# A change to a kernel

A Trainium2 kernel in raw Bass. Each change is traced through the code before it is run; then its result is given, and at the end why.

## The inputs

From the reference program:

~~~python
D_MODEL = 1024
BATCH = 1
SEQ = 512
DEPTH = 2
GRID_W = 64
CTX_LEN = 256
N_MIXERS = 2
N_ATTN_LAYERS = (DEPTH + N_MIXERS - 1) // N_MIXERS
N_RET_LAYERS = DEPTH // N_MIXERS
HEAD_DIM = 64
N_HEADS = D_MODEL // HEAD_DIM
N_KV_HEADS = N_HEADS // 4
GQA_GROUP = N_HEADS // N_KV_HEADS
WINDOW = 128
ATTN_BLOCK = 128
ATTN_PROJ = (N_HEADS + 2 * N_KV_HEADS) * HEAD_DIM
RET_HEADS = D_MODEL // 256
RET_QK_DIM = D_MODEL // RET_HEADS
RET_V_DIM = 2 * D_MODEL // RET_HEADS
RET_VWIDTH = 2 * D_MODEL
RET_CHUNK = 128
RET_PROJ = 2 * D_MODEL + 2 * RET_VWIDTH
D_FF = -(-8 * D_MODEL // (3 * 256)) * 256
ROPE_BASE = 10000.0
EPS = 1e-6
NEG_INF = -1e30
N_GROUPS = 4
GROUP_W = D_MODEL // N_GROUPS
HEADS = 4
HEAD_DIM_2 = GROUP_W // HEADS
CHUNK = 128
DIFF_QK = HEAD_DIM_2 // 2
ROT_HALF = DIFF_QK // 2
ROPE_THETA = 10000.0
Q_BLOCK = 128
D_FF_2 = 2816
G_AU, G_AV, G_BX, G_BB, G_BC, G_CF, G_DQ, G_DK, G_DV = range(9)
IN_COLS = 9 * GROUP_W
KV_COL0 = G_DK * GROUP_W
def setup_inputs(seed=0):
    out = dict(first_inputs(seed))
    for name, value in second_inputs(seed + 1).items():
        if name != "x":
            out[name + "_2"] = value
    return out
def setup_inputs(seed=0):
    import zlib
    import numpy as np
    out = dict(_drawn_inputs(seed))
    spreads = {}
    factors = {'norm1_g': 6.986,
     'norm2_g': 5.839,
     'attn_q_norm': 8.0,
     'attn_k_norm': 8.0,
     'attn_sink': 8.0,
     'ret_gn_g': 8.0,
     'norm1_g_2': 5.331,
     'norm2_g_2': 26.606,
     'gmlp_bs_2': 64.0,
     'lambda_q1_2': 41.89,
     'lambda_k1_2': 5.937,
     'lambda_q2_2': 119.643,
     'lambda_k2_2': 8.0,
     'subln_g_2': 200.0,
     'final_g_2': 23.787,
     'gmlp_ws_2': 2.704}
    for name, (base, spread) in spreads.items():
        noise = np.random.default_rng([zlib.crc32(name.encode()), seed]).standard_normal(out[name].shape)
        drawn = base * np.exp(spread * noise) if base else spread * noise
        out[name] = jnp.asarray(drawn.astype(out[name].dtype))
    for name, factor in factors.items():
        out[name] = (out[name] * factor).astype(out[name].dtype)
    return out
~~~

## The kernel

This version passes the check below. Parts that the changes do not touch are left out, as marked.

~~~python
from contextlib import ExitStack
import concourse.bass as bass
from concourse import mybir
import numpy as np
ALU = mybir.AluOpType
ACT = mybir.ActivationFunctionType
F32 = mybir.dt.float32
F32R = mybir.dt.float32r
BF16 = mybir.dt.bfloat16
AX = mybir.AxisListType.X
P = 128
D = 1024
KT = D // P
S = 512
L = 256
T = S + L
# ... lines 17 to 19 left out
FC = FT // CH
# ... lines 21 to 26 left out
ALL = ((0, S, 0), (S, T, 1))
IMG = ((0, S, 0),)
# ... lines 29 to 41 left out
    def up(self, name, event, by=1):
        h = self.handle(name)
        self.n[name] += by
        self.values[name, event] = self.n[name]
        return h, by
# ... lines 47 to 50 left out
    units, first = [], {}
    def add(key, tensor, indices, n):
        first[key] = len(units)
        units.extend((tensor, i, n) for i in indices)
    def ffn(l):
        for ch in range(CH):
# ... lines 57 to 68 left out
class Memory:
# ... lines 70 to 72 left out
        self.X = t("X", [P, KT, T])
        self.HH = t("HH", [P, KT, T], F32R)
        self.HI6 = self.top - 8 * T
        self.HL = t("HL", [P, KT, T], F32R)
# ... lines 77 to 89 left out
        self.ONE = t("ONE", [P, P])
# ... lines 91 to 94 left out
        self.PS = [ctx.enter_context(nc.psum_tensor(f"PS{b}", [P, 1024], F32)) for b in range(4)]
# ... lines 96 to 114 left out
    def first_ada(self):
        self.AR0 = []
        for i, at in enumerate(FIRST_ADA):
            self.top = at
            self.AR0.append(self.tile(f"AR0{i}", [P, 4, 512]))
        self.top = FIRST_ADA[1] + 4 * 2048
        self.EV0 = self.tile("EV0", [P, 512])
    def feed_forward(self):
        t = self.tile
        self.WK = [t(f"WK{i}", [P, T]) for i in range(3)]
# ... lines 125 to 128 left out
        self.CB = t("CB", [P, 2, D])
# ... lines 130 to 133 left out
        self.NORM = []
# ... lines 135 to 140 stand in the diff
        self.aK = t("aK", [P, 4, 2, T], F32R)
# ... lines 142 to 166 left out
        self.rQH = t("rQH", [P, 2, S], F32R)
        self.rQL = t("rQL", [P, 2, S], F32R)
        self.rKH = t("rKH", [P, 2, T], F32R)
        self.rKL = t("rKL", [P, 2, T], F32R)
# ... lines 171 to 175 left out
        self.rVT = [t(f"rVT{i}", [P, S]) for i in range(2)]
        self.rST = [t(f"rST{i}", [P, S]) for i in range(2)]
# ... lines 178 to 181 left out
        self.rON = t("rON", [P, P])
# ... lines 183 to 186 left out
        self.rSQ = t("rSQ", [P, 4, S])
# ... lines 188 to 191 left out
        self.rDS = t("rDS", [P, NU])[:, :]
        self.rTMP = t("rTMP", [P, NU])[:, :]
    def mixers(self):
        t = self.tile
        Z = self.top
# ... lines 197 to 227 left out
        for i, at in enumerate((Z + 8 * T, Z + 24 * T, self.HI6)):
            self.top = at
            self.CN.append(t(f"CN{i + 1}", [P, 2, S]))
def bank(ps, m):
    return ps[m // 2][:, 512 * (m % 2):512 * (m % 2) + 512]
# ... lines 233 to 235 left out
    return ALL if l in (0, 2) else IMG
def groups(tag):
    if tag in ("1b", "3b", "final"):
        return (0, L, 0), (L, S, 0)
    return ALL if tag != "2a" else ALL[::-1]
def tail_tiles(tag):
    return {"1b": ((4, 5), (6, 7)), "2a": ((), (7,)), "0a": ((), ())}.get(tag, ((6,), (7,)))
# ... lines 243 to 248 stand in the diff
    return M.NORM[tag in ("1a", "2a", "3a", "final")]
def mean_place(ps, tag):
    return ps[0] if tag in ("1a", "2a", "3a") else ps[2]
QK = (8, 9, 0, 1, 2, 3, 4, 5, 6, 7)
# ... lines 253 to 258 stand in the diff
LAG = 3
# ... lines 260 to 274 left out
    for at, k in enumerate(tiles):
# ... lines 276 to 283 left out
    at, v = {}, 0
    for ch in range(CH):
# ... lines 286 to 293 left out
def tensor_program(PE, M, on, FIRST):
    PS, HH, HL, WH, WL = M.PS, M.HH, M.HL, M.WH, M.WL
    def product(u, dst, src, nk, segs, after=None, ready=None, between=None):
# ... lines 297 to 310 left out
    def product_tiles(u, dst, tiles, segs):
        for k in tiles:
            for i, (w, h) in enumerate(((WH, HH), (WH, HL), (WL, HH))):
                for a, b, _ in segs:
                    mm = PE.matmul(dst[:, a:b], w[u % 2][:, k * P:(k + 1) * P], h[:, k, a:b],
                                   start=(k == 0 and i == 0), stop=(k == KT - 1 and i == 2))
        if k == KT - 1:
# ... lines 318 to 324 stand in the diff
                    for k in range(k0, k1):
                        between(g, v, k)
                        if v == 0:
                            PE.wait_ge(*on("h_lo", (tag, g, k)))
# ... lines 329 to 333 left out
    def product_tail(u, src, nk, tag, after):
        hi, lo = src
        for g, (a, b, _) in enumerate(groups(tag)):
            for v in range(2):
# ... lines 338 to 344 left out
                                       start=(k == 0 and i == 0), stop=(k == nk - 1 and i == 2))
# ... lines 346 to 362 stand in the diff
            PE.wait_ge(*on("w_lo", u + v))
# ... lines 364 to 374 left out
    def product_rows(u, nk, k0, width, tiles, dst, first, last, ready=None, paired=False, event=None, between=None, done=True):
        PE.wait_ge(*on("w_lo", u))
        for at in range(nk * len(tiles)):
# ... lines 378 to 391 left out
        for half in range(2):
# ... lines 393 to 422 left out
    def feed_forward(l):
        segs = segments(l)
        gate = "gate_taken" if l < 2 else "gate_taken_conv"
        for ch in range(CH):
            up, down = FIRST["up", l, ch], FIRST["down", l, ch]
            for j in range(FC):
                jj = ch * FC + j
# ... lines 430 to 439 left out
                product(up + 2 * j + 1, PS[1], (HH, HL), KT, segs, free[1])
            for m in range(KT if ch == 0 or l == 1 else KT - 2):
# ... lines 442 to 455 stand in the diff
        def square_sum(p):
# ... lines 457 to 467 left out
        for p in range(2, 10):
            last = p - 1 if p > 2 else 0
# ... lines 470 to 474 left out
        for half in range(2):
# ... lines 476 to 479 left out
        for step in range(HEADS + LAG + 2):
# ... lines 481 to 507 left out
            if i >= 0 and i % 2 == 0:
# ... lines 509 to 515 left out
                tiles = keys(b)
# ... lines 517 to 522 left out
    def retention():
        for h in range(4):
# ... lines 525 to 535 stand in the diff
            product(u + 5, bank(PS, 3), (HH, HL), KT, IMG)
            PE.wait_ge(*on("rK_lo", (h, 1)))
# ... lines 538 to 562 left out
            def variance():
# ... lines 564 to 573 stand in the diff
                    PE.wait_ge(*on("r_gated", (h, n)))
# ... lines 575 to 583 left out
        for g, (a, b, _) in enumerate(groups("1b")):
            for half in range(2):
# ... lines 586 to 595 left out
                mm.then_inc(*(on.up("product", w) if g else on.up("tail", ("1b", half))))
    def mixers(l):
        segs = segments(l)
        n, nt = segs[-1][1], segs[-1][1] // P
# ... lines 600 to 606 stand in the diff
                product_rows(u + v, 4, 4 * v, L, tiles, place, v == 0, v == 1, ("h_lo", f"{l}a", g), True, None,
# ... lines 608 to 735 left out
def scalar_program(AC, M, on, FIRST, UNITS):
    PS, X, HH, MOD = M.PS, M.X, M.HH, M.MOD
    COPY, SQUARE, IDENT, EXP = ACT.Copy, ACT.Square, ACT.Identity, ACT.Exp
    def refill(u):
        if u >= len(UNITS):
            return
        n = UNITS[u][2]
        AC.wait_ge(*on(f"load{u % 2}", u))
        if u > 1:
            AC.wait_ge(*on("product", u - 2))
        AC.activation(M.WH[u % 2][:, 0:n], M.WR[u % 2][:, 0:n], COPY).then_inc(*on.up("w_hi", u))
# ... lines 747 to 751 left out
    def rsqrt(tag, dst, var, tmp, ready):
        AC.wait_ge(*on(*ready))
        AC.activation(dst, var, ACT.Abs_reciprocal_sqrt, bias=M.EPSC[:, 0:1]).then_inc(*on.up("rsqrt", tag))
        AC.wait_ge(*on("rsqrt", tag))
        AC.activation(tmp, dst, SQUARE, scale=0.5 ** 0.5).then_inc(*on.up("rsqrt_half", tag))
    def square(tag, k, n):
        AC.activation(M.WK[k % 2][:, 0:n], X[:, k, 0:n], SQUARE).then_inc(*on.up("squared", (tag, k)))
    def squares(tag, n, tiles):
        for k in tiles:
            if k > 1:
                AC.wait_ge(*on("square_summed", (tag, k - 2)))
            square(tag, k, n)
    def first_norm():
        AC.wait_ge(*on("step", ("scl", 0, 1)))
        for k in range(KT):
# ... lines 767 to 772 left out
# ... lines 773 to 780 stand in the diff
        rsqrt((tag, g), RI[:, a:b], mean_place(PS, tag)[:, a:b], RS[:, a:b], ("mean_square", (tag, g)))
    def high(tag, l, which, g, tiles):
        a, b, j = groups(tag)[g]
        for k in tiles:
            AC.wait_ge(*on("h_scaled", (tag, g, k)))
            AC.activation(HH[:, k, a:b], norm_tiles(M, tag)[2][(KT * g + k) % 5][:, 0:b - a], IDENT,
                          bias=MOD[:, l, 24 * which + k, j:j + 1]).then_inc(*on.up("h_hi", (tag, g, k)))
    def norm(tag, l, which, made, c):
        first, second = tail_tiles(tag)
        for v, tiles in enumerate((first, second)):
# ... lines 791 to 801 left out
        for k in second:
            AC.wait_ge(*on(*made(1, 1)))
            tail_square(tag, k, 1)
# ... lines 805 to 815 stand in the diff
        root("2a", 1)
        high("2a", 2, 0, 1, range(KT))
# ... lines 818 to 823 left out
    def project(l, tag, n):
        u = FIRST["out", l]
        for m in range(KT - 2):
            refill(u + m + 2)
            AC.wait_ge(*on("x_out", (l, m)))
            if m > 1:
                AC.wait_ge(*on("square_summed", (tag, m - 2)))
# ... lines 831 to 841 stand in the diff
                jj, u = ch * FC + j, up + 2 * j
                refill(u + 2)
                AC.wait_ge(*on("product", u))
                if jj:
                    AC.wait_ge(*on("up_taken", (l, jj - 1)))
                if l < 2:
                    AC.activation(SG[:, 0:n], PS[0][:, 0:n], ACT.Silu).then_inc(*on.up("gate_taken", (l, jj)))
                else:
# ... lines 850 to 855 stand in the diff
            for m in range(KT if ch == 0 else KT - 1 if tag == "2a" else KT - 2):
# ... lines 857 to 867 stand in the diff
            src = M.aQ[:, 6 + half, :]
            AC.wait_ge(*on("rope", 8 + half))
# ... lines 870 to 912 left out
        for step in range(HEADS + LAG + 4):
# ... lines 914 to 931 left out
            if i >= 0 and i % 2 == 0:
                b, t = i // 16, i % 16 // 2
                if t % 4 == 3:
                    AC.wait_ge(*on("a_values", i // 2))
# ... lines 936 to 956 stand in the diff
                AC.activation(M.rG[:, e, :], bank(PS, 1 + 2 * e), ACT.Silu).then_inc(*on.up("r_gate", (h, e)))
# ... lines 958 to 975 left out
            for m in range(6):
                AC.wait_ge(*on("r_decayed", (h, m)))
                AC.activation(M.rAH[:, m, :], M.rST[m % 2][:, :], COPY).then_inc(*on.up("rA_hi", (h, m)))
            refill(u + 12)
            AC.wait_ge(*on("product", u + 10))
            AC.activation(M.rG[:, 2, :], bank(PS, 0), ACT.Silu).then_inc(*on.up("r_gate", (h, 2)))
# ... lines 982 to 996 stand in the diff
                        if k > 1:
                            AC.wait_ge(*on("square_summed", ("1b", k - 2)))
                        square("1b", k, S)
    def mixers(l):
        segs = segments(l)
# ... lines 1002 to 1009 stand in the diff
        AC.wait_ge(*on("av_gelu", (l, nt // 2 - 1)))
        for q, t in enumerate((T1, T2)):
            mm = nt // 2
            AC.activation(t[:, 0:mm * L], flat(M.AV, q * mm, (q + 1) * mm), SQUARE).then_inc(*on.up("av_squared", (l, q)))
        rsqrt(("av", l), M.MS[1][:, 0:4 * nt], M.MS[0][:, 0:4 * nt], M.MS[2][:, 0:4 * nt], ("av_mean", l))
        def z_copy(p):
# ... lines 1016 to 1018 left out
            dst, w = (Z[:, z, 0:n], n) if z < 12 else (M.DK[:, z - 12, :], T)
# ... lines 1020 to 1037 left out
        def high(t, zt):
            AC.wait_ge(*on("product", u + 17))
            AC.wait_ge(*(on("sconv", (l, t - 2)) if t > 1 else on("mix_gated", (l, 0))))
            AC.activation(HH[:, t, 0:n], Z[:, zt, 0:n], COPY).then_inc(*on.up("mix_hi", (l, t)))
# ... lines 1042 to 1103 left out
    AC.activation(M.LT[0], M.LT[1], EXP, scale=-1.0).then_inc(*on.up("decay_exp", 0))
# ... lines 1105 to 1119 left out
    norm("1a", 1, 0, lambda v, g: ("x_down", (0, 1, KT - 2 + v, g)), FIRST["ret"])
# ... lines 1121 to 1127 stand in the diff
        AC.wait_ge(*on("mix_lo", (l, 7)))
# ... lines 1129 to 1134 left out
def vector_program(VE, M, on, FIRST, UNITS):
    PS, X, HH, HL, MOD, SCL = M.PS, M.X, M.HH, M.HL, M.MOD, M.SCL
    def refill(u):
        if u >= len(UNITS):
            return
        n = UNITS[u][2]
        VE.wait_ge(*on("w_hi", u))
        VE.tensor_tensor(M.WL[u % 2][:, 0:n], M.WR[u % 2][:, 0:n], M.WH[u % 2][:, 0:n].bitcast(F32),
                         ALU.subtract).then_inc(*on.up("w_lo", u))
# ... lines 1144 to 1154 left out
        for which in range(2):
# ... lines 1156 to 1176 left out
    def newton(tag, dst, var, tmp):
        VE.wait_ge(*on("rsqrt_half", tag))
        step(VE.scalar_tensor_tensor(tmp, var, EPS, tmp, ALU.add, ALU.mult), ("newton", tag))
        VE.scalar_tensor_tensor(dst, tmp, 1.5, dst, ALU.subtract, ALU.mult, reverse0=True).then_inc(*on.up("rms", tag))
        VE.wait_ge(*on("rms", tag))
    def first_norm():
        newton("0a", M.RI[:, 0:T], PS[2][:, 0:T], M.RS[:, 0:T])
        def scaled(k):
            if k > 4:
                VE.wait_ge(*on("h_lo", ("0a", 0, k - 5)))
            VE.tensor_tensor(M.TT[k % 5][:, :], X[:, k, :], M.RI[:, :], ALU.mult).then_inc(*on.up("h_scaled", ("0a", 0, k)))
# ... lines 1188 to 1199 left out
    def root(tag, g):
        a, b, _ = groups(tag)[g]
        RI, RS, _ = norm_tiles(M, tag)
        newton((tag, g), RI[:, a:b], mean_place(PS, tag)[:, a:b], RS[:, a:b])
    def scaled(tag, l, which, g, k):
        a, b, j = groups(tag)[g]
        RI, _, TT = norm_tiles(M, tag)
        at = KT * g + k
        if at > 4:
            VE.wait_ge(*on("h_lo", (tag, (at - 5) // KT, (at - 5) % KT)))
        VE.scalar_tensor_tensor(TT[at % 5][:, 0:b - a], X[:, k, a:b], SCL[:, l, which, k, j:j + 1], RI[:, a:b],
                                ALU.mult, ALU.mult).then_inc(*on.up("h_scaled", (tag, g, k)))
    def low(tag, l, which, g, k):
        a, b, j = groups(tag)[g]
        VE.wait_ge(*on("h_hi", (tag, g, k)))
        VE.scalar_tensor_tensor(HL[:, k, a:b], norm_tiles(M, tag)[2][(KT * g + k) % 5][:, 0:b - a],
                                MOD[:, l, 24 * which + k, j:j + 1], HH[:, k, a:b].bitcast(F32),
                                ALU.add, ALU.subtract).then_inc(*on.up("h_lo", (tag, g, k)))
    def norm(tag, l, which, update, c):
        at = (tag, l, which)
        update(0, 0)
        update(1, 0)
        root(tag, 0)
# ... lines 1223 to 1236 stand in the diff
        root(tag, 1)
        scaled(*at, 0, 7)
        low(*at, 0, 6)
# ... lines 1240 to 1259 stand in the diff
            for k in tiles:
                VE.scalar_tensor_tensor(X[:, k, a:b], X[:, k, a:b], M.FG[:, k:k + 1], norm_tiles(M, "final")[0][:, a:b], ALU.mult,
                                        ALU.mult).then_inc(*on.up("final", (k, g)))
        update = down_tail(3, "final")
# ... lines 1264 to 1272 left out
    def down(l, ch, m, segs, src):
        VE.wait_ge(*on("product", FIRST["down", l, ch] + m))
        for a, b, j in segs:
            i = VE.scalar_tensor_tensor(X[:, m, a:b], src[:, a:b], MOD[:, l, 40 + m, j:j + 1], X[:, m, a:b], ALU.mult, ALU.add)
        i.then_inc(*on.up("x_down", (l, ch, m)))
    def down_tail(l, tag):
        def update(v, g):
            a, b, j = groups(tag)[g]
            m = KT - 2 + v
            VE.wait_ge(*(on("product", FIRST["down", l, 1] + m) if g else on("tail", (tag, v))))
            VE.scalar_tensor_tensor(X[:, m, a:b], tail_place(PS, tag, v, g), MOD[:, l, 40 + m, j:j + 1], X[:, m, a:b],
                                    ALU.mult, ALU.add).then_inc(*on.up("x_down", (l, 1, m, g)))
        return update
    def out_tail(l):
        def update(v, g):
            a, b, j = groups(f"{l}b")[g]
            n = KT - 2 + v
            VE.wait_ge(*(on("product", FIRST["out", l] + n) if g else on("tail", (f"{l}b", v))))
            VE.scalar_tensor_tensor(X[:, n, a:b], tail_place(PS, f"{l}b", v, g), MOD[:, l, 16 + n, j:j + 1], X[:, n, a:b],
                                    ALU.mult, ALU.add).then_inc(*on.up("x_out", (l, n, g)))
# ... lines 1293 to 1310 left out
    def feed_forward(l, ada):
        segs = segments(l)
# ... lines 1313 to 1320 stand in the diff
                jj, u = ch * FC + j, up + 2 * j
                refill(u + 2)
                if l > 1:
# ... lines 1324 to 1327 left out
                    step(i, ("conv", l, jj))
                    for a, b, _ in segs:
# ... lines 1330 to 1335 stand in the diff
                VE.wait_ge(*on("gate_silu" if l > 1 else "gate_taken", (l, jj)))
                if jj:
                    VE.wait_ge(*on("d_lo", (l, ch, j - 1) if j else (l, ch - 1, FC - 1)))
                VE.tensor_tensor(HF[:, 0:n], SG[:, 0:n], PS[1][:, 0:n], ALU.mult).then_inc(*on.up("up_taken", (l, jj)))
                VE.wait_ge(*on("d_hi", (l, jj)))
                VE.tensor_tensor(M.DL[:, j, 0:n], HF[:, 0:n], M.DH[:, j, 0:n].bitcast(F32),
                                 ALU.subtract).then_inc(*on.up("d_lo", (l, ch, j)))
                if ada is not None:
                    ada_tiles(ada, slots["up", ch, j][1:])
# ... lines 1345 to 1350 stand in the diff
                    ada_bias(ada)
# ... lines 1352 to 1380 left out
            VE.tensor_tensor(dst, raw[:, 0:S], M.aT2[:, :], ALU.add).then_inc(*on.up("rope", n))
# ... lines 1382 to 1400 left out
        for at in range(HEADS + LAG + 5):
# ... lines 1402 to 1429 left out
    def retention():
        T1, T2, DC, TMP, DS = M.rVT[0][:, :], M.rVT[1][:, :], M.rDC[:, :], M.rTMP, M.rDS
        def rope(h, what, pa, pb, hi, lo):
            e = (h, what)
            step(VE.tensor_tensor(T1, pa, M.rCOS[:, :], ALU.mult), ("r1", e))
            step(VE.tensor_tensor(T2, pb, M.rSIN[:, :], ALU.mult), ("r2", e))
            VE.tensor_tensor(M.rST[0][:, :], T1, T2, ALU.subtract).then_inc(*on.up("r_half", (h, what, 0)))
            VE.wait_ge(*on("r_half", (h, what, 0)))
            step(VE.tensor_tensor(T1, pa, M.rSIN[:, :], ALU.mult), ("r4", e))
            VE.tensor_tensor(T2, pb, M.rCOS[:, :], ALU.mult).then_inc(*on.up("r_rope", e))
            VE.wait_ge(*on("r_rope", e))
            VE.tensor_tensor(M.rST[1][:, :], T1, T2, ALU.add).then_inc(*on.up("r_half", (h, what, 1)))
            for a in range(2):
# ... lines 1443 to 1461 stand in the diff
            VE.wait_ge(*on("rK_lo0", (h, 1)))
            rope(h, 0, bank(PS, 0), bank(PS, 2), M.rQH, M.rQL)
# ... lines 1464 to 1483 left out
            def low(m):
                VE.wait_ge(*on("rA_hi", (h, m)))
                VE.tensor_tensor(M.rAL[:, m, :], M.rST[m % 2][:, :], M.rAH[:, m, :].bitcast(F32),
                                 ALU.subtract).then_inc(*on.up("rA_lo", (h, m)))
# ... lines 1488 to 1508 left out
                VE.tensor_tensor(M.rO[:, e, :], bank(PS, RS_BANKS[e]), M.rG[:, e, :], ALU.mult).then_inc(*on.up("r_gated", (h, e)))
            SQ = M.rSQ
            for e in range(4):
                VE.wait_ge(*on("r_squared", (h, e)))
                if e:
                    i = VE.tensor_tensor(SQ[:, 0, :], SQ[:, 0, :], SQ[:, e, :], ALU.add)
                    i.then_inc(*(on.up("r_square_sum", h) if e == 3 else on.up("step", ("r_sum", h, e))))
                    if e < 3:
# ... lines 1517 to 1523 stand in the diff
                    if e == 3:
                        gated(3)
                    VE.wait_ge(*on("r_gated", (h, e)))
                    VE.scalar_tensor_tensor(M.rO[:, e, :], M.rO[:, e, :], M.rGG[:, h * 4 + e:h * 4 + e + 1], M.rVT[0][:, :],
                                            ALU.mult, ALU.mult).then_inc(*on.up("y", (h, e)))
                if e > 0:
# ... lines 1530 to 1552 stand in the diff
            VE.wait_ge(*on("av_squared", (l, q)))
# ... lines 1554 to 1568 left out
        def rope(t):
            q, rt, before = Z[:, 10 + t, 0:S] if t < 2 else M.DK[:, t - 2, 0:S], RT[:, :], {1: 0, 2: 1, 3: 2}.get(t)
            VE.wait_ge(*on("z_copied", (l, 10 + t)))
            if before is not None:
                VE.wait_ge(*on("roped", (l, before)))
            step(VE.stream_shuffle(rt, q, [i ^ 8 for i in range(32)]), ("rope_swapped", l, t))
            VE.tensor_tensor(q, q, M.mCOS[:, :], ALU.mult)
            step(VE.tensor_tensor(rt, rt, M.mSIN[:, :], ALU.mult), ("rope_sin", l, t))
            VE.tensor_tensor(q, q, rt, ALU.add).then_inc(*on.up("roped", (l, t)))
# ... lines 1578 to 1620 left out
        def low(k, a, b, src, event):
            VE.wait_ge(*on("mix_hi", event))
            VE.tensor_tensor(HL[:, k, a:b], src, HH[:, k, a:b].bitcast(F32), ALU.subtract).then_inc(*on.up("mix_lo", event))
# ... lines 1624 to 1637 left out
        for at in range(6 * pace + 7):
# ... lines 1639 to 1700 left out
    norm("1a", 1, 0, down_tail(0, "1a"), FIRST["ret"])
# ... lines 1702 to 1708 stand in the diff
        norm(f"{l}b", l, 1, out_tail(l), FIRST["up", l, 0])
# ... lines 1710 to 1713 left out
def pool_program(PO, M, on, dram):
# ... lines 1715 to 1722 stand in the diff
            PO.wait_ge(*on("squared", event))
            PO.wait_ge(*on("square_summed", done))
            PO.tensor_tensor(WK[2][:, a:b], WK[2][:, a:b], WK[k % 2][:, a:b], ALU.add).then_inc(*on.up("square_summed", event))
            done = event
    def modulation(l):
        PO.dma_start(flat(M.CB, 0, 2), dram["cb"][min(l // 2, 1)]).then_inc(*on.up("cb_load", l, 16))
        for v in range(NV):
# ... lines 1730 to 1735 stand in the diff
            w, n = len(keys(i // 16)) * P, i % 16
            if i > 3:
                PO.wait_ge(*on("a_transposed", i - 4))
# ... lines 1739 to 1744 left out
    PO.wait_ge(*on("d_lo", (0, 1, FC - 1)))
    squares("1a", T)
# ... lines 1747 to 1754 stand in the diff
        squares(f"{l}b", segs[-1][1])
# ... lines 1756 to 1759 left out
def sync_program(SP, M, on, FIRST, UNITS, dram, out):
# ... lines 1761 to 1767 left out
    def ada(l, nb, half, buf, after=None):
# ... lines 1769 to 1776 left out
        for ch in range(CH):
# ... lines 1778 to 1789 left out
    for half in range(2):
# ... lines 1791 to 1793 left out
        for half in range(2):
# ... lines 1795 to 1819 left out
    SP.wait_ge(*on("product", FIRST["down", 0, 1] + KT - 1))
    SP.wait_ge(*on("ada_taken", (1, NV - 1)))
# ... lines 1822 to 1834 stand in the diff
    for l in (2, 3):
        SP.wait_ge(*on("product", FIRST["down", l - 1, 1] + KT - 1))
        SP.wait_ge(*on("ada_taken", (l, NV - 1)))
# ... lines 1838 to 1865 left out
    half = dim // 4
# ... lines 1867 to 1872 left out
def layout(x):
# ... lines 1874 to 1895 left out
    cb = np.stack([np.stack([a["c"][0], a["c_ctx"]], 0), np.stack([a["c_2"][0], a["c_ctx_2"]], 0)], 0)
    d["cb"] = np.broadcast_to(cb.reshape(2, 1, 2 * D), (2, P, 2 * D))
    def units(w, kt):
        n = w.shape[1] // P
        return w.reshape(kt, P, n, P).transpose(2, 1, 0, 3).reshape(n, P, kt * P)
# ... lines 1901 to 1913 left out
    for b in range(4):
        key = b * P - P + n
        mask.append(np.where((n >= r) & (n - r <= 2 * P) & (key >= 0) & (key < S), 0.0, -1e31))
    d["mask"] = np.stack(mask, 1).reshape(P, -1).astype(f)
# ... lines 1918 to 1929 stand in the diff
    d["wret"] = np.concatenate(parts + [wi[0:1], wi[FT:FT + 1]], 0)
# ... lines 1931 to 1972 left out
        dram = {k: nc.dram_tensor(f"in_{k}", s, F32, kind="ExternalInput").ap() for k, s in shapes.items()}
        out = nc.dram_tensor("out_x", (KT, P, S), F32, kind="ExternalOutput").ap()
        units, first = plan_units()
# ... lines 1976 to 1993 left out
~~~

## The check

Each version is built for the chip and then run in the instruction-level simulator with its race detector on. The run must end, and the outputs must be finite and agree with the reference within bounds. A version can fail by a data race, a semaphore race, a deadlock, NaN or inf, wrong values, a read of memory that it has not written, or a refusal by the build. The simulator fills memory that was never written with NaN and refuses most reads of bytes that still belong to an earlier tile.

## Change 1, to the kernel above

~~~diff
--- before.py
+++ after.py
@@ -135,6 +135,8 @@
         for i, at in enumerate((4 * FC * T + 2048, 2 * 4 * FC * T)):
             self.top = top + at
             self.NORM.append((t(f"nRI{i}", [P, T]), t(f"nRS{i}", [P, T]), [t(f"nTT{i}{k}", [P, S]) for k in range(5)]))
+            if i == 0:
+                self.SQ4 = [t(f"nSQ{k}", [P, S]) for k in range(4)]
     def attention(self):
         t = self.tile
         self.aQ = t("aQ", [P, 8, T])
@@ -243,6 +245,10 @@
 def tail_place(ps, tag, v, g):
     a, b, _ = groups(tag)[g]
     return ps[v][:, 512 * g:512 * g + b - a]
+def alone(tag):
+    return 4 if tag == "1b" else KT - 1
+def square_place(M, tag, k):
+    return M.SQ4[k - 4] if tag == "1b" else M.WK[k % 2]
 def piece(tag, k, g):
     return (tag, k, g) if k in sum(tail_tiles(tag), ()) else (tag, k)
 def norm_tiles(M, tag):
@@ -253,6 +259,8 @@
 V_PLACES = (0, 1, 2)
 def v_place(ps, m):
     return bank(ps, V_PLACES[m // 2])[:, L * (m % 2):L * (m % 2) + L]
+def ret_out(u, h):
+    return u + 12 + 2 * (h < 3)
 RV_BANKS = (4, 5, 6, 7, 0, 2)
 RS_BANKS = (1, 3, 4, 5, 6, 7)
 HEADS = 6 * 16
@@ -318,7 +326,7 @@
             mm.then_inc(*on.up("product", u))
     def product_groups(u, dst, tag, between):
         for g, (a, b, _) in enumerate(groups(tag)):
-            for k0, k1 in ((0, KT // 2), (KT // 2, KT)) if g == 0 else ((0, KT),):
+            for k0, k1 in ((0, 2), *((k, k + 1) for k in range(2, KT))) if g == 0 else ((0, KT),):
                 for v in range(2):
                     if g == 0 and k0 == 0:
                         PE.wait_ge(*on("w_lo", u + v))
@@ -346,17 +354,25 @@
                 mm.then_inc(*(on.up("product", u + v) if g else on.up("tail", (tag, v))))
     def mean_part(tag, g, i):
         a, b, _ = groups(tag)[g]
-        PE.wait_ge(*(on("squared", piece(tag, KT - 1, g)) if i else on("square_summed", piece(tag, KT - 2, g))))
-        mm = PE.matmul(mean_place(PS, tag)[:, a:b], M.ONE[:, :], M.WK[(2, 1)[i]][:, a:b], start=(i == 0), stop=(i == 1))
-        if i == 1:
+        left = KT - alone(tag)
+        PE.wait_ge(*(on("squared", (tag, alone(tag) + i - 1, g)) if i else on("square_summed", piece(tag, alone(tag) - 1, g))))
+        t = square_place(M, tag, alone(tag) + i - 1)[:, a:b] if i else M.WK[2][:, a:b]
+        mm = PE.matmul(mean_place(PS, tag)[:, a:b], M.ONE[:, :], t, start=(i == 0), stop=(i == left))
+        if i == left:
             mm.then_inc(*on.up("mean_square", (tag, g)))
     def beside_tail(tag, g, v, k):
-        if g == 1 and v == 0 and k in (2, 5):
-            mean_part(tag, 0, k // 5)
+        if g == 1 and v == 0 and k in (2, 4):
+            left = KT - alone(tag)
+            last = len(tail_tiles(tag)[1])
+            for i in range(left - last + 1) if k == 2 else range(left - last + 1, left + 1):
+                mean_part(tag, 0, i)
     def beside_head(tag):
         def between(g, v, k):
             if g == 0 and v == 0 and k in (2, 3):
-                mean_part(tag, 1, k - 2)
+                left = KT - alone(tag)
+                last = len(tail_tiles(tag)[1])
+                for i in range(left - last + 1) if k == 2 else range(left - last + 1, left + 1):
+                    mean_part(tag, 1, i)
         return between
     def product_pair(u, dst, segs, ready, between=None):
         for v in range(2):
@@ -442,14 +458,15 @@
                 after = (None, ("up_taken", (l, (ch + 1) * FC - 1)), (gate, (l, (ch + 1) * FC - 1)))[m] if m < 3 else \
                     ("x_down", (l, ch, m - 2))
                 product(down + m, PS[m % 2 if m else 2], (M.DH, M.DL), FC, segs, after, ("d_lo", l, ch) if m == 0 else None,
-                        context_mean if ch and m == KT - 1 else None)
+                        context_mean if ch and m == 1 else None)
         if l != 1:
             product_tail(down + KT - 2, (M.DH, M.DL), FC, {0: "1a", 2: "3a", 3: "final"}[l],
                          [("x_down", (l, 1, m)) for m in (KT - 4, KT - 3)])
     def context_mean(k):
-        if k == 7:
-            for i in range(2):
-                mean_part("2a", 0, i)
+        if k == 5:
+            PE.wait_ge(*on("context_squared", 0))
+            PE.matmul(mean_place(PS, "2a")[:, S:T], M.ONE[:, :], M.WK[2][:, S:T], start=True, stop=True).then_inc(
+                *on.up("mean_square", ("2a", 0)))
     def attention():
         u = FIRST["qkv"]
         buf = (flat(M.aV, 0, 8).rearrange("p (a n) -> p a n", a=4), M.aAR)
@@ -525,11 +542,7 @@
             u = FIRST["ret"] + 16 * h
             out = lambda n: ("r_out", (h - 1, n)) if h else None
             if h == 0:
-                product_groups(u, PS[2:4], "1a", beside_head("1a"))
-            else:
-                PE.wait_ge(*on("r_gated", (h - 1, 3)))
-                product(u, PS[2], (HH, HL), KT, ALL)
-                product(u + 1, PS[3], (HH, HL), KT, ALL)
+                product_groups(u, (PS[3], PS[2]), "1a", beside_head("1a"))
             product(u + 2, bank(PS, 0), (HH, HL), KT, IMG, out(2))
             product(u + 3, bank(PS, 2), (HH, HL), KT, IMG, out(3))
             product(u + 4, bank(PS, 1), (HH, HL), KT, IMG)
@@ -564,10 +577,14 @@
                 if h == 0:
                     PE.wait_ge(*on("step", "rON"))
                 PE.wait_ge(*on("r_square_sum", h))
-                PE.matmul(bank(PS, 6), M.rON[:, :], M.rSQ[:, 0, :], start=True, stop=True).then_inc(*on.up("r_var", h))
-            product(u + 11, bank(PS, 2), (HH, HL), KT, IMG, ("rV_raw", (h, 5)), None, lambda k: variance() if k == 5 else None)
+                PE.wait_ge(*on("r_gated", (h, 0)))
+                PE.matmul(bank(PS, 1), M.rON[:, :], M.rSQ[:, 0, :], start=True, stop=True).then_inc(*on.up("r_var", h))
+            product(u + 11, bank(PS, 2), (HH, HL), KT, IMG, ("rV_raw", (h, 5)), None, lambda k: variance() if k == 4 else None)
+            if h < 3:
+                product(u + 12, PS[3], (HH, HL), KT, ALL)
+                product(u + 13, PS[2], (HH, HL), KT, ALL, ("r_gated", (h, 3)))
             for n in range(4 if h < 3 else 2):
-                half, w = n % 2, u + 12 + n
+                half, w = n % 2, ret_out(u, h) + n
                 PE.wait_ge(*on("w_lo", w))
                 PE.wait_ge(*(on("r_out", (h, n - 2)) if n > 1 else on("r_gate", (h, 2 + n))))
                 if n < 2:
@@ -600,7 +617,7 @@
         u = FIRST["zin", l]
         place = lambda m: row_place(PS, m)
         def image_mean(at):
-            if at in (4, 6):
+            if at in (3, 6):
                 mean_part(f"{l}a", 1, at // 6)
         for g, tiles in enumerate((range(4, 6), range(4)) if l == 2 else (range(4),)):
             for v in range(2):
@@ -773,8 +790,9 @@
             AC.activation(HH[:, k, :], t[:, :], COPY).then_inc(*on.up("h_hi", ("0a", 0, k)))
     def tail_square(tag, k, g):
         a, b, _ = groups(tag)[g]
-        AC.wait_ge(*on("square_summed", piece(tag, k - 2, g)))
-        AC.activation(M.WK[k % 2][:, a:b], X[:, k, a:b], SQUARE).then_inc(*on.up("squared", (tag, k, g)))
+        if tag != "1b":
+            AC.wait_ge(*on("square_summed", piece(tag, k - 2, g)))
+        AC.activation(square_place(M, tag, k)[:, a:b], X[:, k, a:b], SQUARE).then_inc(*on.up("squared", (tag, k, g)))
     def root(tag, g):
         a, b, _ = groups(tag)[g]
         RI, RS, _ = norm_tiles(M, tag)
@@ -805,11 +823,13 @@
         high(tag, l, which, 0, range(2, 5))
         root(tag, 1)
         high(tag, l, which, 0, range(5, KT))
-        high(tag, l, which, 1, range(KT))
-    def norm_context_first(c):
-        tail_square("2a", KT - 1, 0)
-        root("2a", 0)
-        high("2a", 2, 0, 0, range(KT))
+        if tag == "3a":
+            refill(c + 2)
+        high(tag, l, which, 1, range(4))
+        if tag == "3a":
+            refill(c + 3)
+        high(tag, l, which, 1, range(4, KT))
+    def norm_image(c):
         refill(c + 1)
         AC.wait_ge(*on("x_down", (1, 1, KT - 1)))
         tail_square("2a", KT - 1, 1)
@@ -831,11 +851,7 @@
             square(tag, m, n)
     def feed_forward(l, ada, tag):
         n = segments(l)[-1][1]
-        ns = T if tag == "2a" else n
         SG, HF = M.WK[0], M.WK[1]
-        if ada is not None:
-            AC.wait_ge(*on("cb_load", ada))
-            AC.activation(M.CB[:, :, :], M.CB[:, :, :], ACT.Silu).then_inc(*on.up("cb", ada))
         for ch in range(CH):
             up, down = FIRST["up", l, ch], FIRST["down", l, ch]
             for j in range(FC):
@@ -850,6 +866,9 @@
                     AC.activation(SG[:, 0:n], PS[0][:, 0:n], COPY, scale=M.CW[:, l - 2, jj, 1:2]).then_inc(*on.up("conv_mid", (l, jj)))
                     AC.wait_ge(*on("gate_taken_conv", (l, jj)))
                     AC.activation(SG[:, 0:n], SG[:, 0:n], ACT.Silu).then_inc(*on.up("gate_silu", (l, jj)))
+                if jj == 0 and ada is not None:
+                    AC.wait_ge(*on("cb_load", ada))
+                    AC.activation(M.CB[:, :, :], M.CB[:, :, :], ACT.Silu).then_inc(*on.up("cb", ada))
                 refill(u + 3)
                 AC.wait_ge(*on("up_taken", (l, jj)))
                 AC.activation(M.DH[:, j, 0:n], HF[:, 0:n], COPY).then_inc(*on.up("d_hi", (l, jj)))
@@ -857,11 +876,13 @@
                 refill(down + m + 2)
                 if ch == CH - 1:
                     AC.wait_ge(*on("x_down", (l, ch, m)))
-                    if tag == "2a" and m == 0:
-                        AC.wait_ge(*on("x_load", 1))
                     if m > 1:
                         AC.wait_ge(*on("square_summed", (tag, m - 2)))
-                    square(tag, m, ns)
+                    square(tag, m, n)
+                    if tag == "2a" and m in (2, 3):
+                        if m == 2:
+                            root("2a", 0)
+                        high("2a", 2, 0, 0, range(4 * m - 8, 4 * m - 4))
     def attention():
         u = FIRST["qkv"]
         def key_high(half):
@@ -936,21 +957,24 @@
                     AC.activation(HH[:, t - 3:t + 1, b * P:(b + 1) * P], bank(PS, 6 + t // 4).rearrange(
                         "p (a b) -> p a b", b=P), COPY).then_inc(*on.up("o_hi", (b, t // 4)))
     def retention():
+        def high(h, what, a, dst):
+            AC.wait_ge(*on("r_half", (h, what, a)))
+            AC.activation(dst[:, a, 0:S], M.rST[a][:, :], COPY).then_inc(*on.up("r_hi", (h, what, a)))
+        def keys_high(h):
+            for a in range(2):
+                AC.activation(M.rKH[:, a, S:T], PS[3 - a][:, S:T], COPY).then_inc(*on.up("rK_ctx", (h, a)))
+            for a in range(2):
+                high(h, 1, a, M.rKH)
         for h in range(4):
             u = FIRST["ret"] + 16 * h
-            def high(what, a, dst):
-                AC.wait_ge(*on("r_half", (h, what, a)))
-                AC.activation(dst[:, a, 0:S], M.rST[a][:, :], COPY).then_inc(*on.up("r_hi", (h, what, a)))
-            refill(u + 2)
-            refill(u + 3)
-            for a in range(2):
-                AC.activation(M.rKH[:, a, S:T], PS[2 + a][:, S:T], COPY).then_inc(*on.up("rK_ctx", (h, a)))
-            for a in range(2):
-                high(1, a, M.rKH)
+            if h == 0:
+                refill(u + 2)
+                refill(u + 3)
+                keys_high(0)
             refill(u + 4)
             refill(u + 5)
             for a in range(2):
-                high(0, a, M.rQH)
+                high(h, 0, a, M.rQH)
             for e in range(2):
                 refill(u + 6 + e)
                 AC.wait_ge(*on("product", u + 4 + e))
@@ -982,15 +1006,19 @@
             for e in range(4):
                 AC.wait_ge(*on("r_values", (h, e)))
                 AC.activation(M.rSQ[:, e, :], bank(PS, RS_BANKS[e]), SQUARE).then_inc(*on.up("r_squared", (h, e)))
-            rsqrt(("r", h), M.rVT[0][:, :], bank(PS, 6), M.rVT[1][:, :], ("r_var", h))
+            rsqrt(("r", h), M.rVT[0][:, :], bank(PS, 1), M.rVT[1][:, :], ("r_var", h))
             refill(u + 13)
             AC.wait_ge(*on("product", u + 11))
             AC.activation(M.rG[:, 3, :], bank(PS, 2), ACT.Silu).then_inc(*on.up("r_gate", (h, 3)))
             for e in range(4):
                 AC.wait_ge(*on("y", (h, e)))
                 AC.activation(M.rYH[:, e, :], M.rO[:, e, :], COPY).then_inc(*on.up("y_hi", (h, e)))
+            if h < 3:
+                refill(u + 14)
+                refill(u + 15)
+                keys_high(h + 1)
             for n in range(4 if h < 3 else 2):
-                refill(u + 14 + n)
+                refill(ret_out(u, h) + 2 + n)
                 if h == 3:
                     AC.wait_ge(*on("r_out", (3, n)))
                     for k in (2 * n, 2 * n + 1):
@@ -1002,8 +1030,9 @@
         n, nt = segs[-1][1], segs[-1][1] // P
         u = FIRST["zin", l]
         Z, T1, T2, GELU = M.Z, M.mT1, M.mT2, ACT.Gelu_apprx_tanh
-        for v in range(2):
-            refill(u + 2 + v)
+        if l == 2:
+            for v in range(2):
+                refill(u + 2 + v)
         AC.wait_ge(*on("product", u + 1))
         for i in range(nt // 2):
             AC.activation(flat(M.AV, 2 * i, 2 * i + 2), bank(PS, 4 + i), GELU).then_inc(*on.up("av_gelu", (l, i)))
@@ -1121,7 +1150,7 @@
     retention()
     norm("1b", 1, 1, lambda v, g: ("r_out", (3, 2 + v, g)), FIRST["up", 1, 0])
     feed_forward(1, 2, "2a")
-    norm_context_first(FIRST["zin", 2])
+    norm_image(FIRST["zin", 2])
     for l in (2, 3):
         n = segments(l)[-1][1]
         mixers(l)
@@ -1223,14 +1252,14 @@
         scaled(*at, 0, 0)
         update(0, 1)
         scaled(*at, 0, 1)
+        refill(c)
         low(*at, 0, 0)
-        refill(c)
         scaled(*at, 0, 2)
+        update(1, 1)
         low(*at, 0, 1)
-        update(1, 1)
+        refill(c + 1)
         scaled(*at, 0, 3)
         low(*at, 0, 2)
-        refill(c + 1)
         for k in range(4, 7):
             scaled(*at, 0, k)
             low(*at, 0, k - 1)
@@ -1240,20 +1269,22 @@
         scaled(*at, 1, 0)
         low(*at, 0, 7)
         for k in range(1, KT):
+            if tag == "3a" and k in (1, 5):
+                refill(c + 2 + k // 5)
             scaled(*at, 1, k)
             low(*at, 1, k - 1)
         low(*at, 1, 7)
-    def norm_context_first(c):
-        for g in range(2):
-            if g == 1:
-                down(1, 1, KT - 1, IMG, PS[1])
-                refill(c + 1)
-            root("2a", g)
-            for k in range(KT + 1):
-                if k < KT:
-                    scaled("2a", 2, 0, g, k)
-                if k:
-                    low("2a", 2, 0, g, k - 1)
+    def norm_part(tag, l, which, g, tiles):
+        for k in range(len(tiles) + 1):
+            if k < len(tiles):
+                scaled(tag, l, which, g, tiles[k])
+            if k:
+                low(tag, l, which, g, tiles[k - 1])
+    def norm_image(c):
+        down(1, 1, KT - 1, IMG, PS[1])
+        refill(c + 1)
+        root("2a", 1)
+        norm_part("2a", 2, 0, 1, range(KT))
     def last_norm():
         def scale(g, tiles):
             a, b, _ = groups("final")[g]
@@ -1313,8 +1344,6 @@
         n = segs[-1][1]
         SG, HF = M.WK[0], M.WK[1]
         slots = ada_slots()
-        if ada is not None:
-            VE.wait_ge(*on("cb", ada))
         for ch in range(CH):
             up, first = FIRST["up", l, ch], FIRST["down", l, ch]
             for j in range(FC):
@@ -1330,6 +1359,8 @@
                         i = VE.scalar_tensor_tensor(SG[:, a:b - 1], PS[0][:, a + 1:b], cw[:, 2:3], SG[:, a:b - 1], ALU.mult, ALU.add)
                     i.then_inc(*on.up("gate_taken_conv", (l, jj)))
                 if ada is not None:
+                    if jj == 0:
+                        VE.wait_ge(*on("cb", ada))
                     ada_tiles(ada, slots["up", ch, j][:1])
                 refill(u + 3)
                 VE.wait_ge(*on("product", u + 1))
@@ -1345,6 +1376,10 @@
             for m in range(KT if ch == 0 else KT - 1 if l == 1 else KT - 2):
                 down(l, ch, m, segs, PS[m % 2 if m else 2])
                 refill(first + m + 2)
+                if l == 1 and ch == 1 and m in (2, 3):
+                    if m == 2:
+                        root("2a", 0)
+                    norm_part("2a", 2, 0, 0, range(4 * m - 8, 4 * m - 4))
                 if ada is not None:
                     ada_tiles(ada, slots.get(("down", ch, m), ()))
                 if ada is not None and ch == CH - 1 and m == 0:
@@ -1443,19 +1478,21 @@
                 VE.wait_ge(*on("r_hi", (h, what, a)))
                 VE.tensor_tensor(lo[:, a, 0:S], M.rST[a][:, :], hi[:, a, 0:S].bitcast(F32), ALU.subtract).then_inc(
                     *on.up("rK_lo0" if what else "rQ_lo", (h, a)))
+        def keys_turned(h, last):
+            VE.wait_ge(*on("product", last))
+            rope(h, 1, PS[3][:, 0:S], PS[2][:, 0:S], M.rKH, M.rKL)
+            for a in range(2):
+                VE.wait_ge(*on("rK_ctx", (h, a)))
+                VE.tensor_tensor(M.rKL[:, a, S:T], PS[3 - a][:, S:T], M.rKH[:, a, S:T].bitcast(F32),
+                                 ALU.subtract).then_inc(*on.up("rK_lo", (h, a)))
         for h in range(4):
             u = FIRST["ret"] + 16 * h
-            refill(u + 2)
-            refill(u + 3)
             if h == 0:
+                refill(u + 2)
+                refill(u + 3)
                 VE.wait_ge(*on("table", "retention"))
                 VE.memset(M.rON[:, :], 1.0 / 512).then_inc(*on.up("step", "rON"))
-            VE.wait_ge(*on("product", u + 1))
-            rope(h, 1, PS[2][:, 0:S], PS[3][:, 0:S], M.rKH, M.rKL)
-            for a in range(2):
-                VE.wait_ge(*on("rK_ctx", (h, a)))
-                VE.tensor_tensor(M.rKL[:, a, S:T], PS[2 + a][:, S:T], M.rKH[:, a, S:T].bitcast(F32),
-                                 ALU.subtract).then_inc(*on.up("rK_lo", (h, a)))
+                keys_turned(0, u + 1)
             refill(u + 4)
             refill(u + 5)
             VE.wait_ge(*on("product", u + 3))
@@ -1517,7 +1554,7 @@
                         VE.wait_ge(*on("step", ("r_sum", h, e)))
                 if e < 3:
                     gated(e)
-            newton(("r", h), M.rVT[0][:, :], bank(PS, 6), M.rVT[1][:, :])
+            newton(("r", h), M.rVT[0][:, :], bank(PS, 1), M.rVT[1][:, :])
             refill(u + 13)
             for e in range(5):
                 if e < 4:
@@ -1530,23 +1567,29 @@
                     VE.wait_ge(*on("y_hi", (h, e - 1)))
                     VE.tensor_tensor(M.rYL[:, e - 1, :], M.rO[:, e - 1, :], M.rYH[:, e - 1, :].bitcast(F32),
                                      ALU.subtract).then_inc(*on.up("y_lo", (h, e - 1)))
+            o = ret_out(u, h)
+            if h < 3:
+                refill(u + 14)
+                refill(u + 15)
+                keys_turned(h + 1, u + 13)
             for n in range(4 if h < 3 else 2):
                 half = n % 2
-                VE.wait_ge(*on("product", u + 12 + n))
+                VE.wait_ge(*on("product", o + n))
                 for v in range(2):
                     f = 2 * n + v
                     i = VE.scalar_tensor_tensor(X[:, f, 0:S], PS[half][:, 512 * v:512 * v + 512], MOD[:, 1, 16 + f, 0:1],
                                                 X[:, f, 0:S], ALU.mult, ALU.add)
                 i.then_inc(*on.up("r_out", (h, n)))
-                refill(u + 14 + n)
+                refill(o + 2 + n)
     def mixers(l):
         segs = segments(l)
         n, nt = segs[-1][1], segs[-1][1] // P
         u = FIRST["zin", l]
         lam0 = 0.8 - 0.6 * float(np.exp(-0.3 * (l - 2)))
         Z, T1, T2, RT, AV, LAM, LQ = M.Z, M.mT1, M.mT2, M.mRT, M.AV, M.LAM, M.LQ
-        for v in range(2):
-            refill(u + 2 + v)
+        if l == 2:
+            for v in range(2):
+                refill(u + 2 + v)
         g = 4 * nt
         for q, t in enumerate((T1, T2)):
             mm = nt // 2
@@ -1702,7 +1745,7 @@
     retention()
     norm("1b", 1, 1, retention_tail, FIRST["up", 1, 0])
     feed_forward(1, 2)
-    norm_context_first(FIRST["zin", 2])
+    norm_image(FIRST["zin", 2])
     for l in (2, 3):
         mixers(l)
         project(l, segments(l))
@@ -1715,8 +1758,8 @@
     X, WK = M.X, M.WK
     def squares(tag, n):
         PO.memset(WK[2][:, 0:n], 0.0).then_inc(*on.up("square_summed", (tag, -1)))
-        tail = [k for k in sum(tail_tiles(tag), ()) if k < KT - 1]
-        pieces = [((tag, k), 0, n, k) for k in range(KT - 1 - len(tail))]
+        tail = [k for k in sum(tail_tiles(tag), ()) if k < alone(tag)]
+        pieces = [((tag, k), 0, n, k) for k in range(alone(tag) - len(tail))]
         pieces += [((tag, k, g), a, b, k) for g, (a, b, _) in enumerate(groups(tag)) for k in tail]
         done = (tag, -1)
         for event, a, b, k in pieces:
@@ -1730,6 +1773,18 @@
             if v > 2:
                 PO.wait_ge(*on("ada_taken", (l, v - 3)))
             PO.dma_start(M.AT[v % 3][:, :], dram["adat"][l - 1, v]).then_inc(*on.up(f"mod_load{v % 3}", (l, v), 16))
+    def context_squares():
+        SUM = WK[2][:, S:T]
+        PO.wait_ge(*on("x_load", 1))
+        PO.tensor_tensor(SUM, X[:, 0, S:T], X[:, 0, S:T], ALU.mult).then_inc(*on.up("context_step", 0))
+        for k in range(1, KT):
+            t = WK[k % 2][:, S:T]
+            if k > 2:
+                PO.wait_ge(*on("context_step", (k - 2, 1)))
+            PO.tensor_tensor(t, X[:, k, S:T], X[:, k, S:T], ALU.mult).then_inc(*on.up("context_step", (k, 0)))
+            PO.wait_ge(*on("context_step", (k, 0)))
+            i = PO.tensor_tensor(SUM, SUM, t, ALU.add)
+            i.then_inc(*(on.up("context_step", (k, 1)) if k < KT - 1 else on.up("context_squared", 0)))
     def attention():
         PO.wait_ge(*on("aSK", 0))
         for i in range(HEADS):
@@ -1747,8 +1802,9 @@
     PO.wait_ge(*on("y_lo", (3, 3)))
     squares("1b", S)
     modulation(2)
+    context_squares()
     PO.wait_ge(*on("d_lo", (1, 1, FC - 1)))
-    squares("2a", T)
+    squares("2a", S)
     for l in (2, 3):
         segs = segments(l)
         PO.wait_ge(*on("mix_lo", (l, 7)))
@@ -1822,13 +1878,14 @@
     table("retention", ((M.rCOS[:, :], dram["cos256"]), (M.rSIN[:, :], dram["sin256"]), (M.rGG[:, :], dram["gngain"])))
     u = FIRST["ret"]
     for h in range(4):
-        if h:
-            SP.wait_ge(*on("r_out", (h - 1, 3)))
-        if h == 1:
-            SP.wait_ge(*on("h_lo", ("1a", 1, KT - 1)))
-            SP.dma_start(M.X[:, :, S:T], dram["xc2"].rearrange("p (k t) -> p k t", k=KT)).then_inc(*on.up("x_load", 1, 16))
-        SP.dma_start(M.rDS, dram["dist"]).then_inc(*on.up("r_dist_load", h, 16))
         for n in range(16):
+            if n == 2 * (h > 0):
+                if h:
+                    SP.wait_ge(*on("r_out", (h - 1, 3)))
+                if h == 1:
+                    SP.wait_ge(*on("h_lo", ("1a", 1, KT - 1)))
+                    SP.dma_start(M.X[:, :, S:T], dram["xc2"].rearrange("p (k t) -> p k t", k=KT)).then_inc(*on.up("x_load", 1, 16))
+                SP.dma_start(M.rDS, dram["dist"]).then_inc(*on.up("r_dist_load", h, 16))
             load(u + 16 * h + n + 2)
     SP.wait_ge(*on("r_out", (3, 3, 1)))
     feed_forward(1)
@@ -1918,12 +1975,14 @@
     w, wo = a["ret_w_qkvg"][0], a["ret_w_o"][0]
     pair = np.concatenate([np.arange(64), np.arange(128, 192), np.arange(64, 128), np.arange(192, 256)])
     parts = []
+    parts.append(units(w[:, D + pair], KT))
     for h in range(4):
-        parts.append(units(w[:, D + 256 * h + pair], KT))
         parts.append(units(w[:, 256 * h + pair], KT))
         parts.append(units(w[:, 4 * D + 512 * h:4 * D + 512 * h + 256], KT))
         parts.append(w[:, 2 * D + 512 * h:2 * D + 512 * (h + 1)].reshape(4, 2, P, 512).transpose(0, 2, 1, 3).reshape(4, P, UNIT))
         parts.append(units(w[:, 4 * D + 512 * h + 256:4 * D + 512 * (h + 1)], KT))
+        if h < 3:
+            parts.append(units(w[:, D + 256 * (h + 1) + pair], KT))
         u = wo[512 * h:512 * (h + 1)].reshape(4, P, 4, 2, P).transpose(2, 1, 3, 0, 4)
         parts.append(u.reshape(4, P, UNIT))
     wi = units(a["ffn_w_in"][1], KT)
~~~

### Trace

1. Hunks in the diff's order.
- Memory: `SQ4`, four [P, S] tiles after `NORM[0]`.
- Helpers: `alone`, `square_place`, `ret_out`.
- PE `product_groups`: group 0 is cut into (0,2), then single k.
- PE `mean_part`, `beside_tail`, `beside_head`: `1b` sums four squares by matmul.
- PE `feed_forward`: `context_mean` moves from m == KT - 1 to m == 1, and now waits on the new semaphore `context_squared`.
- PE `retention`: the next head's keys are computed early into PS[3]/PS[2]; variance moves from bank 6 to bank 1.
- PE `image_mean`: (3, 6) in place of (4, 6).
- AC: `tail_square`, `norm` (two `3a` refills), `norm_image`, the CB Silu moved to jj == 0, context normalised at m = 2, 3, keys early, `rsqrt` from bank 1.
- VE: mirrors of those.
- PO: `squares` stops at `alone`; new `context_squares`.
- SP: the h > 0 waits and `x_load` move to n == 2.
- Host: key units reordered in `wret`.

2. `SQ4` placement. D_FF = ceil(8192/768) * 256 = 2816, so 22 tiles; with two chunks, FC = 11 and 4*FC*T = 33792. `NORM[0]` starts at 35840 and takes 3072 + 3072 + 5*2048 = 16384, ending at 52224. `SQ4` ends at 60416, and `NORM[1]` starts at 67584. These do not overlap. Which retention tiles share 52224..60416 stands in lines left out.

3. `mean_part` for `1b`: alone = 4, left = 4. i = 0 reads WK[2] after `square_summed` ("1b", 3); i = 1..4 read SQ4[0..3] after `squared` ("1b", 4..7, g). With last = 2, k == 2 does i = 0, 1, 2 and the later call does 3, 4. For the other tags left = 1 and last = 1, giving i = 0, then i = 1 on WK[1], the same as before. PO's tail filter `k < alone(tag)` leaves pieces 0..3 for `1b`, so the sum holds exactly tiles 0..3. This closes.

4. `product_groups`: does the finer cut let `between` overwrite a mean that VE still reads? `between(g, v, k)` at k = 2 runs after the (0,2) piece, which waited `h_lo` for k = 0 and 1. VE's `root(tag, 0)` precedes `low(*at, 0, 0)`, so the group-0 mean has been consumed. For the split into v = 0, 1, the two destinations are different banks. Closed by the `h_lo` wait at k = 1.

5. VE `norm`: `refill(c)` now precedes `low(0, 0)`. It waits `w_hi` c, for which AC needs `product` c - 2, which comes from the preceding PE tail. VE has already issued `scaled` 0 and 1. `refill(c + 1)` follows `update(1, 1)` and `low(0, 1)`. No printed line makes AC need a later VE instruction; AC's exact placement is in lines left out.

6. `context_mean`, followed by hand. The PE call is:
`product(down + m, PS[m % 2 if m else 2], (M.DH, M.DL), FC, segs, after, ..., context_mean if ch and m == 1 else None)`
The loop around it is `for m in range(KT if ch == 0 or l == 1 else KT - 2)`. Formerly the condition was m == KT - 1 = 7. With ch = 1 and l != 1 the range is 0..5, so 7 occurred only for l = 1. Does m == 1 keep that restriction? For l = 0, ch = 1, m takes 0, 1, 2, 3, 4, 5, so m == 1 is met. The same happens for l = 2 and l = 3. Nothing in the condition names l.

7. What layer 0 then executes. `product` runs over nk = FC = 11, so k reaches 5 (the old test was at k == 7, in the same loop). At k == 5:
`PE.wait_ge(*on("context_squared", 0))`
The only increment of that semaphore is in PO's `context_squares`, at k = KT - 1: `on.up("context_squared", 0)`. It is incremented once in the program.

8. When PO gets there. PO's order is `PO.wait_ge(*on("d_lo", (0, 1, FC - 1)))`, `squares("1a", T)`, later `PO.wait_ge(*on("y_lo", (3, 3)))`, `squares("1b", S)`, `modulation(2)`, `context_squares()`. `y_lo` (3, 3) is VE's low half of retention head 3, after `r_gated`, whose sums are PE matmuls of `retention()`. `context_squares` itself waits `x_load` 1, which SP issues at h == 1 after `r_out` (0, 3) and `h_lo` ("1a", 1, 7).

9. The cycle: PE in layer 0's down product (unit `down` + 1, chunk 1) waits for `context_squared`; PO cannot give it before `y_lo` (3, 3); that needs PE matmuls placed after layer 0's feed-forward in PE's own stream. Could another engine free PE? No other printed line raises `context_squared`, and the engine's stream is in program order with the wait in it. Could layer 0 skip the function? `{0: "1a", 2: "3a", 3: "final"}[l]` and `FIRST["down", 0, 1]` show layer 0 uses it. The stall holds on every schedule.

10. Does something fail earlier? Before that point layer 0 differs by the `beside_tail` index (4 for 5), VE's refill order and the CB Silu. The Silu on AC waits `cb_load` after the first gate and before `refill(u + 3)`; VE waits `cb` after issuing its own `refill(u + 2)`, and AC's path to `cb` needs only `product` u and the load. No cycle, and CB is read by VE only after the wait.

11. Remaining places, briefly. Unit counts: heads 0..2 hold 4 Q/G, 4 V, 2 G, 2 K, 4 out = 16 after a 2-unit prefix, and `ret_out` gives u + 14 for h < 3 and u + 12 for h = 3; the sequence agrees with `wret`, and head 3 ends at u + 16. Keys in PS[3]/PS[2] agree with `PS[3 - a]` in both readers. Variance in bank 1 waits `r_gated` (h, 0), which is the last reader of RS_BANKS[0] = 1. The `3a` refills of c + 2 and c + 3 need `product` c and c + 1, which read group 0 only. SP's loads for them lie in lines left out.

12. Weighing. `mean_square` ("2a", 0) is also raised once per layer by the same unguarded condition, which would upset the count, but that is never reached. The certain and first fault is PE's wait in layer 0, ahead of its only producer by the whole of retention. The forecast is a hang, found when the simulator can make no progress.

Verdict before the run: it deadlocks (chance of passing: 4 in 100).

### Result

The version deadlocked.

~~~text
DeadlockException: Deadlock detected!
simulate(): machine quiescent with 54 timeline(s) still parked — deadlock:
  core 0 I-20456: parked on SemWait { wait: SyncWait { sync_type: semaphore, id: 113, ant_name: Some("product"), wait_mode: sem_ge_imm, wait_value: Some(74), wait_reg: None }, receive_overhead_ns: 8 }
  core 0 I-24584: parked on SemWait { wait: SyncWait { sync_type: semaphore, id: 113, ant_name: Some("product"), wait_mode: sem_ge_imm, wait_value: Some(74), wait_reg: None }, receive_overhead_ns: 7 }
[cut]
~~~

## Trying a fix

Steps 6 to 9 found it. Both printed parks wait for `product` 74, likely layer 0's second chunk at `down + 1`; PE's own park is cut away. The m == 1 call must regain the layer 1 restriction that m == KT - 1 implied.

~~~diff
--- before.py
+++ after.py
@@ -459,5 +459,5 @@
                     ("x_down", (l, ch, m - 2))
                 product(down + m, PS[m % 2 if m else 2], (M.DH, M.DL), FC, segs, after, ("d_lo", l, ch) if m == 0 else None,
-                        context_mean if ch and m == 1 else None)
+                        context_mean if l == 1 and ch and m == 1 else None)
         if l != 1:
             product_tail(down + KT - 2, (M.DH, M.DL), FC, {0: "1a", 2: "3a", 3: "final"}[l],
~~~

Layers 0, 2 and 3 no longer wait for `context_squared`, and `mean_square` ("2a", 0) is raised once. In layer 1, PO can reach `context_squares` before PE's wait, since `modulation(2)` needs only earlier `ada_taken` counts. The mean goes to columns S:T of PS[0], beside the image bank. A risk stays in code never reached before: `SQ4` over retention tiles, the early keys, and the two refills of `3a`, all partly resting on left-out lines. Chance of passing: 82 in 100.

The patched version passed the check.

The run confirms that the layer test cures the deadlock in the simulator; the patched version was not run on a chip. It adds no order and gives up no part of the change: layer 1 still takes the context mean at `m == 1`. The pass covers the other hunks only together. The naming of the units behind `product` and the remark on `modulation(2)` guess at left-out lines. No other printed place needs mending.

## Why change 1 failed

The deciding rule comes from the code: an in-order stream must not wait for an increment that depends on its own later work. Before the change, `m == KT - 1` kept the call out of chunk 1 of every layer but layer 1. A chip would hang too (not run); the Trainium skill's page on debugging hangs lists unsatisfiable semaphore waits.

The trace in hindsight. Steps 6 to 9 decided it, and they hold. The recounts agree: `nRI`, `nRS` and five `nTT` take 16384 bytes, `SQ4` ends at 60416, and the `1b` sum runs i = 0..2, then 3 and 4.

Step 12's second fault, `mean_square` ("2a", 0) raised in every layer, is absent from the patched version, because the same layer test removes it.

The pass of the patched version settles, for the simulator, the doubts about `SQ4`'s neighbours in step 2, the refill placement in step 5 and the `3a` loads in step 11. Those steps rested partly on left-out lines, and said so. Step 7 also assumed that `product` hands `between` its k, in lines left out. Step 10's list of what differs in layer 0 before the wait does not name the finer cut in `product_groups`. Layer 0's first up products may pass through it in lines left out. The cut does not touch the cause found in steps 6 to 9.

To carry over. When a callback moves to another loop index, check whether the old index was silently restricting it to one layer. If it now waits on a semaphore, trace that semaphore's only producer back to the waiting engine's own later work.
